# A change to a kernel

A Trainium2 kernel in Tile. Each change is traced through the code before it is run; then its result is given, and at the end why.

## The inputs

From the reference program:

~~~python
D_MODEL = 1024
BATCH = 1
SEQ = 1024
DEPTH = 2
N_META = 16
N_A_LAYERS = DEPTH // 2
N_B_LAYERS = DEPTH - N_A_LAYERS
POOL_WINDOWS = (2, 4, 8, 16)
N_POOL_GROUPS = len(POOL_WINDOWS)
POOL_GROUP_DIM = D_MODEL // N_POOL_GROUPS
HEAD_DIM = 64
N_Q_HEADS = D_MODEL // HEAD_DIM
N_KV_HEADS = max(1, N_Q_HEADS // 8)
GROUP = N_Q_HEADS // N_KV_HEADS
ATTN_DIM = N_Q_HEADS * HEAD_DIM
KV_DIM = N_KV_HEADS * HEAD_DIM
WINDOW = 128
BLOCK = 128
N_BUCKETS = 32
MAX_DISTANCE = 128
D_FF = (((8 * D_MODEL + 2) // 3 + 255) // 256) * 256
EPS = 1e-6
PAD_FRONT = (-N_META) % BLOCK
kernel_name = "yoco_pool_swa_sink_hybrid"
_drawn_inputs = setup_inputs
def setup_inputs(seed: int = 0) -> dict:
    key = jax.random.key(seed)
    ks = jax.random.split(key, 24)
    f32 = jnp.float32
    def nrm(k, shape, scale):
        return jax.random.normal(k, shape, f32) * scale
    def gain(k, shape):
        return jnp.ones(shape, f32) + 0.05 * jax.random.normal(k, shape, f32)
    return {
        "x": nrm(ks[0], (BATCH, SEQ, D_MODEL), 1.0),
        "meta_tokens": nrm(ks[1], (N_META, D_MODEL), 1.0),
        "norm_mix_pre": gain(ks[2], (DEPTH, D_MODEL)),
        "norm_mix_post": gain(ks[3], (DEPTH, D_MODEL)),
        "norm_ffn_pre": gain(ks[4], (DEPTH, D_MODEL)),
        "norm_ffn_post": gain(ks[5], (DEPTH, D_MODEL)),
        "pool_w": nrm(ks[6], (N_A_LAYERS, N_POOL_GROUPS, POOL_GROUP_DIM, POOL_GROUP_DIM), POOL_GROUP_DIM ** -0.5),
        "pool_scale": gain(ks[7], (N_A_LAYERS, D_MODEL)) + 0.05 * jax.random.normal(ks[8], (N_A_LAYERS, D_MODEL), f32),
        "kv_norm": gain(ks[9], (D_MODEL,)),
        "w_k": nrm(ks[10], (D_MODEL, KV_DIM), D_MODEL ** -0.5),
        "b_k": nrm(ks[11], (KV_DIM,), 0.02),
        "w_v": nrm(ks[12], (D_MODEL, KV_DIM), D_MODEL ** -0.5),
        "b_v": nrm(ks[13], (KV_DIM,), 0.02),
        "w_q": nrm(ks[14], (N_B_LAYERS, D_MODEL, ATTN_DIM), D_MODEL ** -0.5),
        "b_q": nrm(ks[15], (N_B_LAYERS, ATTN_DIM), 0.02),
        "w_o": nrm(ks[16], (N_B_LAYERS, ATTN_DIM, D_MODEL), ATTN_DIM ** -0.5),
        "b_o": nrm(ks[17], (N_B_LAYERS, D_MODEL), 0.02),
        "sinks": nrm(ks[18], (N_B_LAYERS, N_Q_HEADS), 0.5),
        "rel_bias": nrm(ks[19], (N_BUCKETS, N_Q_HEADS), 0.3),
        "w_gate_up": nrm(ks[20], (DEPTH, D_MODEL, 2 * D_FF), D_MODEL ** -0.5),
        "w_down": nrm(ks[21], (DEPTH, D_FF, D_MODEL), D_FF ** -0.5),
    }
def setup_inputs(seed=0):
    import zlib
    import numpy as np
    out = dict(_drawn_inputs(seed))
    spreads = {}
    factors = {'b_k': 44.238, 'b_q': 5.253, 'sinks': 8.0}
    for name, (base, spread) in spreads.items():
        noise = np.random.default_rng([zlib.crc32(name.encode()), seed]).standard_normal(out[name].shape)
        drawn = base * np.exp(spread * noise) if base else spread * noise
        out[name] = __import__('jax').numpy.asarray(drawn.astype(out[name].dtype))
    for name, factor in factors.items():
        out[name] = (out[name] * factor).astype(out[name].dtype)
    return out
~~~

## The kernel

This version passes the check below. Parts that the changes do not touch are left out, as marked.

~~~python
import math
from contextlib import ExitStack
import concourse.bass as bass
import concourse.tile as tile
from concourse import mybir
from concourse.masks import make_identity
from concourse._compat import with_exitstack
F32 = mybir.dt.float32
F32R = mybir.dt.float32r
AF = mybir.ActivationFunctionType
ALU = mybir.AluOpType
P = 128
D = 1024
NK = D // P
L = 1040
NMETA = 16
DFF = 2816
NF = DFF // P
NH = 16
EPS = 1e-6
NEG = -1.0e30
WINDOWS = (2, 4, 8, 16)
CA = ((0, 528, 264), (528, 512, 512))
CB = ((16, 512, 512), (528, 512, 512))
C3 = float(3.0 * 2.0 ** (-2.0 / 3.0))
LNA = float(math.log(2.0) / -3.0)
(V_PRE0, V_POST0, V_FPRE0, V_FPOST0, V_KV, V_PRE1, V_POST1, V_FPRE1, V_FPOST1,
 V_SCALE, V_BO, V_BQ) = (8 * i for i in range(12))
V_BK, V_BV, V_SINK, NV = 96, 97, 98, 114
EW = 368
E_FROM, E_TO = 112, 256
BW = 240
WARM = 38
BASES = (0, 240, 480, 720, 800)
SQ_BUFS = 3
TAIL_POOL = ((0, 2, 4, 6), (0, 2, 4, 6), (1, 4))
TAIL_SUMMED = (8, 0)
TAIL_LAG = (1, 5, 0)
TAIL_AHEAD = (0, 0, 1)
SQUARE_DVE = ((0, 1),)
LO_POOL = ((1, 1), (2, 1))
MBAND_ENG = 'vggg'
TAIL = (slice(0, 256), slice(256, 512))
Q_FIRST = (12, 12)
ON_DVE = ("S2", "A22")
AHEAD = 2
FILL = (0.6, 3.8, 0.4)
FILL_S = 2.0
FILL_0 = (2.0, 4.0)
@with_exitstack
def trunk(ctx, tc, x_tok, x_ch, w_gu, w_dn, w_qkv, w_o, w_pool, vecs, bias, band, mband, out):
    nc = tc.nc
    PSUM = bass.MemoryType.PSUM
    cnt = [0]
    def name(s):
        cnt[0] += 1
        return f"{s}_{cnt[0]}"
    def pool(nm, bufs, side="left", space=None):
        kw = {} if space is None else {"space": space}
        if space is None:
            kw["side"] = side
        return tc.tile_pool(name=nm, bufs=bufs, reuse_waits="tile", **kw)
    dram = ctx.enter_context(tc.tile_pool(name="dram", bufs=1, space=bass.MemoryType.DRAM))
# ... lines 64 to 69 left out
    nrp = ctx.enter_context(pool("nrp", 1))
    ctx.enter_context(tc.manual_schedule(engines={nc.tensor.engine}))
    xs, actd, held_d = {}, {}, {}
    for st in range(3):
        for c in range(2):
            xs[st, c] = dram.tile([P, NK, CA[c][1]], F32, name=f"xs{st}{c}")
    for layer, ch in enumerate((CA, CB)):
        for c in range(2):
            actd[layer, c] = dram.tile([P, NF, ch[c][1]], F32, name=f"act{layer}{c}")
        held_d[layer] = dram.tile([P, Q_FIRST[layer], 2, ch[0][1]], F32, name=f"held{layer}")
    vec = const.tile([P, NV], F32, name="vec")
    nc.sync.dma_start(vec, vecs)
    nvec = const.tile([P, NV], F32, name="nvec")
    nc.vector.tensor_scalar(nvec, vec, -1.0, None, op0=ALU.mult)
    ones = const.tile([P, P], F32, name="ones")
    nc.vector.memset(ones, 1.0 / D)
    ident = const.tile([P, P], F32, name="ident")
    make_identity(nc, ident)
    epsb = const.tile([P, 1], F32, name="epsb")
    nc.vector.memset(epsb, EPS)
    lnab = const.tile([P, 1], F32, name="lnab")
# ... lines 91 to 93 left out
    def step():
        try:
            passed.append(next(background[0]))
        except StopIteration:
            background.pop(0)
            passed.clear()
    def tick(k=1):
        for _ in range(k):
            if background:
                step()
    def drain(mark=None):
        while background and (mark is None or mark not in passed):
            step()
    def push(gen):
        background.append(gen)
        return gen
    def drain_to(gen):
        while any(g is gen for g in background):
            step()
    def lnexp_table(after):
        ld = nc.scalar.preload_act_table_set("natural_log_exp_and_others")
        if after is not None:
            tc.add_manual_dep(ld.ins, after.ins.name,
                              mybir.DependencyInfo(mybir.DependencyClass.NoSync, mybir.DependencyReason.DATA),
                              reason="table for the norm")
        return ld
    def banks_of(newbank, n, s):
        return [(newbank()[:, :s], slice(i, i + s)) for i in range(0, n, s)]
    def mm3(ps, wh, wl, xh, xl, first, last):
        for a, b, st, sp in ((wh, xh, first, False), (wh, xl, False, False), (wl, xh, False, last)):
            for t, sl in ps:
                nc.tensor.matmul(t, a, b[:, sl], start=st, stop=sp)
    def split(hi, lo, src, eng=None):
        nc.scalar.copy(hi, src)
        (eng or nc.vector).tensor_tensor(lo, src, hi.bitcast(F32), op=ALU.subtract)
    def load_w(src, gain=None, pl=None, tag="w8", eng=None):
        w = (pl or wp).tile([P, 2, 1024], F32R, tag=tag, name=name("w8"))
        raw = rawp.tile([P, 1024], F32, tag="raw", name=name("raw"))
        nc.sync.dma_start(raw, src)
        if gain is not None:
            k = gain.shape[-1]
            v = raw.rearrange("p (k n) -> p k n", k=k)
            nc.gpsimd.tensor_tensor(v, v, gain.unsqueeze(2).to_broadcast([P, k, 1024 // k]), op=ALU.mult)
        split(w[:, 0], w[:, 1], raw, eng or nc.gpsimd)
        return w
    def rstd(msrc, n, h, dst, after):
        l = tmp.tile([P, n], F32, tag="sq", name=name("l"), bufs=SQ_BUFS)
        with tc.issue_after(lnexp_table(after).ins):
            for m, sl in msrc:
                nc.scalar.activation(l[:, sl], m, AF.Ln, bias=epsb)
            nc.scalar.activation(l, l, AF.Exp, bias=lnab, scale=-0.5)
        for m, sl in msrc:
            nc.vector.scalar_tensor_tensor(out=h[:, sl], in0=m, scalar=EPS, in1=l[:, sl], op0=ALU.add, op1=ALU.mult)
        nc.vector.tensor_tensor(h, h, l, op=ALU.mult)
        nc.vector.scalar_tensor_tensor(out=dst, in0=h, scalar=-C3, in1=l, op0=ALU.add, op1=ALU.mult)
    def mean_bc(ps, src, first=True, last=True):
        for t, sl in ps:
            mi = nc.tensor.matmul(t, ones, src[:, sl], start=first, stop=last)
        return mi
    class Squares:
        def __init__(self, n, s, newbank, eng=None, summed=None):
            self.n, self.s, self.newbank, self.eng = n, s, newbank, eng
            self.summed = (NK if summed is None else summed) if eng is not None else 0
            self.acc = tmp.tile([P, n], F32, tag="acc", name=name("acc"))
            self.k, self.wait, self.ps = 0, [], None
        def add(self, src):
            if self.summed and self.k == 0:
                nc.scalar.activation(self.acc, src, AF.Square)
            else:
                q = tmp.tile([P, self.n], F32, tag="sq", name=name("sq"), bufs=SQ_BUFS)
                nc.scalar.activation(q, src, AF.Square)
                if self.k < self.summed:
                    self.eng.tensor_tensor(self.acc, self.acc, q, op=ALU.add)
                else:
                    self.wait.append((q, self.k))
# ... lines 169 to 171 left out
        def start(self):
            if self.ps is None:
                self.ps = banks_of(self.newbank, self.n, self.s)
                if self.summed:
                    self.mi = mean_bc(self.ps, self.acc, True, self.summed == NK)
        def pop(self):
            self.start()
            q, k = self.wait.pop(0)
            self.mi = mean_bc(self.ps, q, k == 0, k == NK - 1)
        def mean(self):
            self.start()
            while self.wait:
                self.pop()
            return self.ps, self.mi, self.acc
    def whole(hi, lo):
        return lambda m: (hi[:, m], lo[:, m])
    def halves(t0, t1):
        return lambda m: ((t0, t1)[m // 4][:, m % 4], (t0, t1)[m // 4][:, 4 + m % 4])
    def split_x(dst, m, src, gpre, hi_eng="a"):
        hi, lo = dst(m)
        if gpre is None:
            if hi_eng == "v":
                nc.vector.tensor_copy(hi, src)
            else:
                nc.scalar.copy(hi, src)
            nc.vector.tensor_tensor(lo, src, hi.bitcast(F32), op=ALU.subtract)
        else:
            g = vec[:, gpre + m:gpre + m + 1]
# ... lines 200 to 203 left out
            nc.vector.scalar_tensor_tensor(out=lo, in0=src, scalar=g, in1=hi.bitcast(F32),
                                           op0=ALU.mult, op1=ALU.subtract)
    def follow(ins, prev):
        if prev is not None:
            tc.add_manual_dep(ins.ins, prev.ins.name,
                              mybir.DependencyInfo(mybir.DependencyClass.NoSync, mybir.DependencyReason.DATA),
                              reason="order of the blocks")
    def post_norm(sq, lag, y, cols, gpost, xsrc, xdst, pre_nr=None, nr_out=None, dst=None, gpre=None,
# ... lines 212 to 215 left out
        ps, mi, h = sq.mean()
        R = nrp.tile([P, n], F32, tag="R", name=name("R"))
        if pre_nr is None:
            rstd(ps, n, h, R, mi)
        else:
# ... lines 221 to 223 left out
            mi = nc.vector.tensor_tensor(R, R, pn, op=ALU.mult)
            rstd([(R, slice(0, n))], n, h, R, mi)
            nc.vector.tensor_tensor(R, R, pn, op=ALU.mult)
        for _ in range(lag_r):
# ... lines 228 to 231 left out
        prev, xl, late = None, {}, []
        op = ALU.subtract if pre_nr is None else ALU.add
        pairs = [(k, k + 4) if comb else (2 * k, 2 * k + 1) for k in range(4)]
        sl = [slice(a, b + 1, b - a) for a, b in pairs]
        def finish(z):
            k, i = divmod(z, 2)
# ... lines 238 to 246 left out
            if nr_out is not None:
                sq2.add(x)
            if i:
                nc.sync.dma_start(xdst[:, sl[k], cols], xl[k])
# ... lines 251 to 253 left out
        for z in range(NK):
            k, i = divmod(z, 2)
            m = pairs[k][i]
            if i == 0:
                if res is None:
                    xl[k] = xlp.tile([P, 2, n], F32, tag="xl", name=name("xl"))
# ... lines 260 to 281 left out
    def combine(k, x, gpre, n, X, x0):
        n0 = x0.shape[-1]
        g1 = xlp.tile([P, 2, n0], F32, tag="xl", name=name("g1"))
        g0 = xlp.tile([P, 2, n0], F32, tag="xl", name=name("g0"))
# ... lines 286 to 292 left out
        def out(w, src):
            split(X[w][:, k], X[w][:, 4 + k], src)
        nc.vector.tensor_tensor(g0[:, 0], g1[:, 0], g0[:, 0], op=ALU.subtract)
        out("T1", g0[:, 0])
        nc.vector.tensor_tensor(g1[:, 0], g1[:, 1], g1[:, 0], op=ALU.subtract)
        out("T3", g1[:, 0])
        out("B22", g1[:, 1])
        nc.vector.tensor_tensor(g1[:, 1], g1[:, 1], g0[:, 0], op=ALU.subtract)
        out("T2", g1[:, 1])
        nc.vector.tensor_tensor(g0[:, 1], g0[:, 1], g1[:, 1], op=ALU.subtract)
        out("T4", g0[:, 1])
    def load_x(dst, src, n, gpre, hi_eng="a"):
        for m in range(NK):
            if m % 2 == 0:
                xl = xlp.tile([P, 2, n], F32, tag="xl", name=name("xl"))
                nc.sync.dma_start(xl, src[:, m:m + 2])
            split_x(dst, m, xl[:, m % 2], gpre, hi_eng)
            yield
    def newbig(n, dt=F32R):
        return big.tile([P, NK, n], dt, tag="big", name=name("big"))
    def nr_tile(store, c, n):
        def f():
            store[c] = nrp.tile([P, n], F32, tag=f"nr{c}", name=name("nr"))
            return store[c]
        return f
    def gate_up(layer, chunks, X, nr, bank, extra, before, finish):
# ... lines 319 to 321 left out
        ring = [wp.tile([P, 2, 2, 512], F32R, tag="w8", name=name("ring")) for _ in range(4)]
        slots = [t[:, i] for t in ring for i in range(2)]
        def sv(t):
            return t[:, :n0].rearrange("p (a b) -> p a b", a=ns)
        def prod(b, w, x, first):
            for k in range(4):
                for z, (i, j) in enumerate(((0, 0), (0, 1), (1, 0))):
                    for a in range(ns):
                        nc.tensor.matmul(b[:, a, :s], w[:, i, k * P:k * P + P], X[x][:, 4 * j + k, a * s:a * s + s],
                                         start=first and k == 0 and z == 0, stop=k == 3 and z == 2,
                                         skip_group_check=not first)
                if k % 2:
                    tick()
        def raw_block(q, k2):
            raw = rawp.tile([P, 1024], F32, tag="raw", name=name("raw"))
            nc.sync.dma_start(raw, w_gu[layer, q, k2])
            return raw
        def gate0(b, t):
            nc.vector.tensor_tensor(sv(t), b[:, :, :s], sv(nr[0]), op=ALU.mult)
            nc.scalar.activation(t, t, AF.Silu, scale=-1.0)
# ... lines 342 to 344 left out
        def fetch(q, k2):
            if q < NF:
                if q % 2 == 0:
                    held_raw[q, k2] = raw_block(q, k2)
                else:
                    held_raw[q, k2] = more[:, k2]
                    nc.sync.dma_start(more[:, k2], w_gu[layer, q, k2])
        def raws(q):
            Q = blocks[q]
            if Q.w is None:
                G, U = held_raw.pop((q, 0)), held_raw.pop((q, 1))
                s1, s2 = (tmp.tile([P, 512], F32, tag="sq", name=name(x), bufs=SQ_BUFS) for x in ("s1", "s2"))
                A11, A12, A21, A22 = G[:, :512], G[:, 512:], U[:, :512], U[:, 512:]
                v(s1, A21, A22, op=ALU.add)
                v(A21, A11, A21, op=ALU.subtract)
                v(s2, A22, A21, op=ALU.subtract)
                Q.w = {"A11": A11, "A12": A12, "A22": A22, "S1": s1, "S2": s2, "S3": A21}
            return Q.w
        def operand(q, what):
            src = what() if callable(what) else raws(q)["S2" if what == "S4" else what]
            w = slots[count[0] % len(slots)]
            count[0] += 1
            split(w[:, 0], w[:, 1], src, nc.vector if what in ON_DVE else nc.gpsimd)
            if what == "S2":
                v(src, raws(q)["A12"], src, op=ALU.subtract)
            if what == ("A12" if q >= nfirst else "S2"):
                fetch(q + 2, 0)
            elif what == "A22":
                fetch(q + 2, 1)
            return w
        v = nc.vector.tensor_tensor
        count = [0]
        def run(jobs):
            ready = []
            for t, (_, _, job) in enumerate(jobs):
                while len(ready) < min(len(jobs), t + len(slots) - 1):
                    q, what, _ = jobs[len(ready)]
                    ready.append(operand(q, what))
                job(ready[t])
        def first(qs):
            jobs = []
            def p1(q):
                def job(w):
                    Q = blocks[q] = Block()
                    Q.b = bank()
                    prod(Q.b, w, "B11", True)
                    Q.s1 = tmp.tile([P, n0], F32, tag="tmp", name=name("s1"))
                    nc.scalar.copy(sv(Q.s1), Q.b[:, :, :s])
                    nc.sync.dma_start(held_d[layer][:, q, 0], Q.s1)
                return job
            def p2(q):
                def job(w):
                    Q = blocks[q]
                    prod(Q.b, w, "B21", False)
                    if q == 0:
                        finish()
                    t0 = tmp.tile([P, n0], F32, tag="tmp", name=name("t0"))
                    gate0(Q.b, t0)
                    nc.sync.dma_start(held_d[layer][:, q, 1], t0)
                return job
# ... lines 405 to 410 left out
            def weights(t):
                if t % 2 == 0:
                    pair[0] = rawp.tile([P, 2, 512], F32, tag="raw", name=name("raw"))
                    for i in range(2):
                        q, half, _ = jobs[t + i]
                        nc.sync.dma_start(pair[0][:, i], w_gu[layer, q, 0, :, 512 * half:512 * half + 512])
                return pair[0][:, t % 2]
            return [(q, lambda t=t: weights(t), job) for t, (q, half, job) in enumerate(jobs)]
        def steps(q):
            Q = blocks[q] = Block()
            Q.w, full = None, q >= Q_FIRST[layer]
            def held():
                Q.st = xlp.tile([P, 2, n0], F32, tag="xl", name=name("st"))
                Q.s1, Q.t0 = Q.st[:, 0], Q.st[:, 1]
            def p6(w):
                if not full:
                    held()
                    nc.sync.dma_start(Q.st, held_d[layer][:, q])
                Q.u2 = tmp.tile([P, n0], F32, tag="acc", name=name("u2"))
                Q.u3 = tmp.tile([P, n0], F32, tag="tmp", name=name("u3"))
                Q.b2 = bank()
                prod(Q.b2, w, "T2", True)
                v(sv(Q.u2), Q.b2[:, :, :s], sv(Q.s1), op=ALU.add)
            def p1(w):
                held()
                Q.b1 = bank()
                prod(Q.b1, w, "B11", True)
                nc.scalar.copy(sv(Q.s1), Q.b1[:, :, :s])
            def p2(w):
                prod(Q.b1, w, "B21", False)
                gate0(Q.b1, Q.t0)
            def p5(w):
                Q.b3 = bank()
                prod(Q.b3, w, "T1", True)
                v(sv(Q.u3), Q.b3[:, :, :s], sv(Q.u3), op=ALU.add)
            def p7(w):
                prod(Q.b2, w, "T3", False)
                v(sv(Q.u3), Q.b2[:, :, :s], sv(Q.s1), op=ALU.add)
            def p4(w):
                prod(Q.b2, w, "T4", False)
                v(sv(Q.s1), Q.b2[:, :, :s], sv(Q.s1), op=ALU.add)
                v(Q.s1, Q.s1, Q.t0, op=ALU.mult)
                nc.sync.dma_start(ad[0][:, q], Q.s1)
            def p3(w):
                prod(Q.b3, w, "B22", False)
                v(sv(Q.u2), Q.b3[:, :, :s], sv(Q.u2), op=ALU.add)
                t1, a1 = Q.u2[:, :n1], Q.u3[:, :n1]
                nc.gpsimd.tensor_tensor(t1, t1, nr[1], op=ALU.mult)
                nc.scalar.activation(t1, t1, AF.Silu, scale=-1.0)
                v(a1, a1, t1, op=ALU.mult)
                nc.sync.dma_start(ad[1][:, q], a1)
# ... lines 462 to 472 left out
        more = wp.tile([P, 2, 1024], F32, tag="w8", name=name("more"))
# ... lines 474 to 485 left out
    def down(layer, chunks, passes, newd, wd, a2, ar, done):
        z = [0]
        def wt():
            z[0] += 1
            return (wd if z[0] % 3 == 0 else wp).tile([P, 2, 1024], F32R, tag="w8", name=name("w8"))
        for c, cols, ms, late, latek in passes:
# ... lines 492 to 494 left out
            def mm(m, k):
                if m not in held:
                    held[m] = banks_of(newd, n, s)
                a, w = kept[k]
                o = (m - ms[0]) * P
                mm3(held[m], w[:, 0, o:o + P], w[:, 1, o:o + P], a[:, 0], a[:, 1], k == 0, k == NF - 1)
            for k in range(NF):
                nw = len(ms) * P
                w = wt()
                raw = rawp.tile([P, nw], F32, tag="raw", name=name("raw"))
                nc.sync.dma_start(raw, w_dn[layer, k * P:(k + 1) * P, ms[0] * P:ms[0] * P + nw])
                split(w[:, 0, :nw], w[:, 1, :nw], raw, nc.gpsimd)
                a = a2.tile([P, 2, n], F32R, tag="a2", name=name("a2"))
                at = ar.tile([P, n], F32, tag="ar", name=name("ar"))
# ... lines 509 to 523 left out
    def newbank():
        return cur["bank"]()
    y1p = pool("y1A", 1, "right")
    y1pool = y1p.__enter__()
    with pool("y0A", 1, "right") as y0pool, pool("wdA", 2, "right") as wd, pool("actA", 2) as actp, \
            pool("ppaA", 4, space=PSUM) as ppa, pool("ppdA", 4, space=PSUM) as ppd:
        def newa():
            return ppa.tile([P, 512], F32, tag="a", name=name("a"))
        def newd():
            return ppd.tile([P, 512], F32, tag="d", name=name("d"))
        cur["bank"] = newd
        lnexp_table(None)
        warm = newa()
        for i in range(WARM):
            nc.tensor.matmul(warm[:, :P], ones, ones, start=True, stop=True)
        E = actp.tile([P, 4, EW], F32R, tag="act", name="E")
        nb = 4 * (E_TO - E_FROM)
        first = y0pool.tile([P, nb + 2048], F32, tag="y", name="first")
        Ef = first[:, :nb].rearrange("p (g n) -> p g n", g=4)
        xtb = first[:, nb:].rearrange("p (i n) -> p i n", i=2)
        nc.gpsimd.memset(E.bitcast(F32), 0.0)
        E0 = xlp.tile([P, 4, BW], F32R, tag="xl", name="E0")
        nc.vector.memset(E0.bitcast(F32), 0.0)
        xta = y1pool.tile([P, 4, 1024], F32, tag="y", name="xta")
        M, xb, xt, ph, plo = [], {}, {}, {}, {}
        def token_load(i, h):
            k = 2 * i + h
            t0 = BASES[i] - NMETA + P * h
            xt[i, h] = raw = xta[:, k % 6] if k % 6 < 4 else xtb[:, k % 6 - 4]
            if t0 < 0:
                nc.vector.memset(raw[:NMETA], 0.0)
                nc.sync.dma_start(raw[NMETA:], x_tok[:P - NMETA, :])
            else:
                nc.sync.dma_start(raw, x_tok[t0:t0 + P, :])
        def token_block(i, h):
            xb[i, h] = (wd if i == 0 else wp).tile([P, 2, 1024], F32R, tag="w8", name=name("xr"))
            hi, lo = xb[i, h][:, 0], xb[i, h][:, 1]
            raw = xt[i, h]
            sc = const.tile([P, 4], F32, tag="sc", name=name("sc"), bufs=4)
            if (i, h) in SQUARE_DVE:
                nc.vector.tensor_tensor_reduce(out=hi, in0=raw, in1=raw, scale=1.0, scalar=0.0, op0=ALU.mult,
                                               op1=ALU.add, accum_out=sc[:, 0:1])
            else:
                nc.scalar.activation(hi, raw, AF.Square, accum_out=sc[:, 0:1])
            nc.vector.tensor_scalar(sc[:, 1:2], sc[:, 0:1], 1.0 / D, EPS, op0=ALU.mult, op1=ALU.add)
            nc.scalar.activation(sc[:, 2:3], sc[:, 1:2], AF.Ln)
            nc.scalar.activation(sc[:, 2:3], sc[:, 2:3], AF.Exp, bias=lnab, scale=-0.5)
            nc.vector.tensor_tensor(sc[:, 1:2], sc[:, 1:2], sc[:, 2:3], op=ALU.mult)
            nc.vector.tensor_tensor(sc[:, 1:2], sc[:, 1:2], sc[:, 2:3], op=ALU.mult)
            nc.vector.scalar_tensor_tensor(out=sc[:, 3:4], in0=sc[:, 1:2], scalar=-C3, in1=sc[:, 2:3],
                                           op0=ALU.add, op1=ALU.mult)
            if (i, h) in LO_POOL:
                nc.vector.tensor_scalar(raw, raw, sc[:, 3:4], None, op0=ALU.mult)
# ... lines 577 to 579 left out
            nc.vector.scalar_tensor_tensor(out=lo, in0=raw, scalar=sc[:, 3:4], in1=hi.bitcast(F32),
                                           op0=ALU.mult, op1=ALU.subtract)
        def band_window(i, ticks=False):
            o0, o1 = BASES[i], BASES[i] + BW
            if i == 4:
                o0 += BW - (o1 - BASES[i - 1] - BW)
            for cb in range(NK):
                g, cs = cb // 2, slice(cb * P, (cb + 1) * P)
                ps = newd()[:, :BW]
                terms = []
# ... lines 590 to 592 left out
                if i == 0:
                    x0 = xb[0, 0]
                    terms += [(x0[:32, 0, cs], M[g][:, 0]), (x0[:32, 1, cs], M[g][:, 0]), (x0[:32, 0, cs], M[g][:, 1])]
                for z, (a, b) in enumerate(terms):
                    nc.tensor.matmul(ps, a, b, start=z == 0, stop=z == len(terms) - 1)
                for c in range(2):
                    a, b = max(o0, CA[c][0]), min(o1, CA[c][0] + CA[c][1])
                    if a < b:
                        sl = slice(a - CA[c][0], b - CA[c][0])
                        split(ph[c][:, cb, sl], plo[c][:, cb, sl], ps[:, a - BASES[i]:b - BASES[i]])
                if ticks:
                    tick()
        def pool_linear(c, ph, plo, y, wps, sq):
            _, n, s = CA[c]
            for m in range(NK):
                g, nb = m // 2, m % 2
                ps = banks_of(newa, n, s)
                for kc in range(2):
                    o = ((g % 2) * 2 + kc) * 256 + nb * P
                    w = wps[g // 2]
                    mm3(ps, w[:, 0, o:o + P], w[:, 1, o:o + P], ph[:, 2 * g + kc], plo[:, 2 * g + kc],
                        kc == 0, kc == 1)
                for t, sl in ps:
                    nc.scalar.activation(y[:, m, sl], t, AF.Copy, scale=vec[:, V_SCALE + m:V_SCALE + m + 1])
                sq.add(y[:, m])
                tick()
        for h in range(2):
            token_load(0, h)
        nc.sync.dma_start(Ef, band)
        for q in range(2):
            mf = xlp.tile([32, 2, 2, BW], F32, tag="xl", name=name("mf"))
            nc.sync.dma_start(mf, mband[:, 2 * q:2 * q + 2])
            for g in range(2):
                mr = tmp.tile([32, 2, BW], F32R, tag=("tmp", "acc")[q], name=name("mr"))
# ... lines 627 to 654 left out
        y0 = y0pool.tile([P, NK, 528], F32, tag="y", name="yp0")
        sq = Squares(528, 264, newa, nc.gpsimd)
        pool_linear(0, ph[0], plo[0], y0, wps, sq)
        X = {"B11": newbig(528), "B21": newbig(528)}
        chain[0] = push(post_norm(sq, 4, y0, slice(0, 528), V_POST0, x_ch[:, :, 0:528], xs[0, 0], None,
                                  nr_tile(nr, 0, 528), halves(X["B11"], X["B21"]), V_FPRE0, bank2=newbank, lag_r=5,
                                  lag2=12, hi_eng="v"))
        band_window(3, True)
        band_window(4, True)
        y1 = y1pool.tile([P, NK, 512], F32, tag="y", name="yp1")
# ... lines 665 to 668 left out
    with pool("x2A", 1, "right") as p2, pool("x1A", 1, "right") as p1, pool("x3A", 1, "right") as p3, \
            pool("pguA", 4, space=PSUM) as pgu:
        def bank_a():
            return pgu.tile([P, 2, 512], F32, tag="g", name=name("g"))
        cur["bank"] = lambda: bank_a()[:, 0]
        for t, pl in (("T2", p2), ("T1", p1), ("T3", p3)):
            X[t] = pl.tile([P, NK, 528], F32R, tag="x", name=name(t))
        X["B22"], X["T4"] = newbig(528), newbig(528)
        chain[1] = push(post_norm(sq, 4, y1, slice(0, 512), V_POST0, x_ch[:, :, 528:], xs[0, 1], None,
                                  nr_tile(nr, 1, 512), None, V_FPRE0, pace=4, comb=(X, xs[0, 0])))
        gate_up(0, CA, X, nr, bank_a, lambda: y1pool.tile([P, 4096], F32R, tag="y", name="extra"),
                lambda: None, lambda: drain_to(chain[0]))
    y1p.__exit__(None, None, None)
    with pool("arA", 3, "right") as ar, pool("a2A", 4, "right") as a2, pool("wdA2", 2, "right") as wd, \
            pool("pdnA", 8, space=PSUM) as pdn:
        def newd():
            return pdn.tile([P, 512], F32, tag="d", name=name("d"))
        cur["bank"] = newd
        def done_a(c, cols, ms, held):
            n = CA[c][1]
# ... lines 689 to 697 left out
            for m in ms:
                for i, (t, sl) in enumerate(held[m]):
                    if (m + i) % 2:
                        nc.vector.tensor_copy(y[:, m, sl], t)
                    else:
                        nc.scalar.copy(y[:, m, sl], t)
            for m in ms:
                sqa[c].add(y[:, m])
            if c == 0 and ms[-1] == NK - 1:
                xa[0] = (newbig(n), newbig(n))
                chain[2] = push(post_norm(sqa[0], 1, y, slice(0, n), V_FPOST0, xs[0, 0], xs[1, 0], nr[0],
                                          nr_tile(nra, 0, n), whole(*xa[0]), lag2=100, pace=2))
        down(0, CA, ((0, slice(0, 528), range(4), 0, 1), (0, slice(0, 528), range(4, 8), 0, 1),
                     (1, slice(0, 512), range(8), 2, 3)), newd, wd, a2, ar, done_a)
        drain("x")
    wpb = []
    with pool("wdB", 2, "right") as wd, pool("wpb", 1, "right") as wpb_, pool("att", 2) as att, pool("pp_mm", 3, space=PSUM) as pp_mm, pool("pp_o", 1, space=PSUM) as pp_o, \
# ... lines 715 to 717 left out
        def bank(tag):
            return banks[tag].tile([P, 512], F32, tag=tag, name=name(tag))
        def spare(z):
            return wpb[0] if z else wp
        def newmm():
            return bank("mm")
        def newt():
            return bank("t")
        cur["bank"] = newt
        sqa[1].newbank = newmm
        background.append(post_norm(sqa[1], 2, ya_ffn[1], slice(0, 512), V_FPOST0, xs[0, 1], xs[1, 1], nr[1],
                                    nr_tile(nra, 1, 512), lag2=6))
        KK = big.tile([P, 2, 2, L], F32R, tag="big", name="KK")
        V = att.tile([P, 2, 2, 6 * P], F32R, tag="V", name="V", bufs=1)
        w_order = []
        def w_load():
            if w_order:
                src, g = w_order.pop(0)
                w_ahead.append(load_w(src, None if g is None else vec[:, g:g + NK], wd))
        def w_next():
            w = w_ahead.pop(0)
            w_load()
            return w
        def kv_evac(c, which, i, ps):
            t0, n, s = CA[c]
            sl = slice(i * s, (i + 1) * s)
            gsl = slice(t0 + i * s, t0 + (i + 1) * s)
            if which == 0:
                t = tmp.tile([P, s], F32, tag="tmp", name=name("kt"))
                nc.vector.tensor_tensor(t, ps, nra[c][:, sl], op=ALU.mult)
                nc.vector.tensor_scalar(t, t, nvec[:, V_BK:V_BK + 1], 0.125, op0=ALU.add, op1=ALU.mult)
                for kv in range(2):
                    src = t[64 * kv:64 * kv + 64]
                    own = KK[64 * kv:64 * kv + 64, kv, 0, gsl]
                    nc.scalar.copy(own, src)
                    nc.scalar.copy(KK[64 - 64 * kv:128 - 64 * kv, kv, 0, gsl], src)
                    for q in range(2):
                        nc.vector.tensor_tensor(KK[64 * q:64 * q + 64, kv, 1, gsl], src, own.bitcast(F32),
                                                op=ALU.subtract)
            else:
                if i == 0:
                    vts[c] = att.tile([P, n], F32, tag="vt", name=name("vt"), bufs=1)
                vT = vts[c]
                nc.vector.tensor_tensor(vT[:, sl], ps, nra[c][:, sl], op=ALU.mult)
                nc.scalar.activation(vT[:, sl], vT[:, sl], AF.Identity, scale=-1.0, bias=vec[:, V_BV:V_BV + 1])
        def kv_proj(c):
            t0, n, s = CA[c]
            hi, lo = xa[c]
            held = []
            for which in range(2):
                w = kvw[c, which] if c == 0 else w_next()
                for i in range(n // s):
                    sl = slice(i * s, (i + 1) * s)
                    ps = bank("s" if c == 0 and which == 0 else "mm")[:, :s]
                    for k in range(NK):
                        mm3([(ps, slice(0, s))], w[:, 0, k * P:(k + 1) * P], w[:, 1, k * P:(k + 1) * P],
                            hi[:, k, sl], lo[:, k, sl], k == 0, k == NK - 1)
                        if c == 0 and (2 * which + i, k) == (1, 1):
                            drain_to(chain[2])
                        if k % 4 == 3 and k < NK - 1:
                            yield 12 * s * 0.00042
                    held.append((c, which, i, ps))
                    while held and c in nra:
                        kv_evac(*held.pop(0))
                    yield 12 * s * 0.00042
        vts = {}
        def v_block(c, j):
            a = 0 if j == 0 else NMETA + P * (j - 1)
            rows = NMETA if j == 0 else P
            r = 64 + P * (j % 5)
            ps = bank("t")
            nc.tensor.transpose(ps[:rows, :P], vts[c][:, a - CA[c][0]:a - CA[c][0] + rows], ident)
            pv = ps[:rows, :P].rearrange("p (k d) -> p k d", k=2)
            hv = V[:rows, :, 0, r:r + 64]
            nc.scalar.copy(hv, pv)
            nc.vector.tensor_tensor(V[:rows, :, 1, r:r + 64], pv, hv.bitcast(F32), op=ALU.subtract)
        units = [(c, hg) for c in range(2) for hg in range(4)]
        nu = len(units)
        qs, os_, ya, bs, st, sqo = {}, {}, {}, {}, {}, {}
        def q_proj(u):
            c, hg = units[u]
            hi, lo = xa[c]
            o = NMETA if c == 0 else 0
            sl = slice(o, o + 512)
            q = None
            for j in range(2):
                w = w_next()
                ps = bank("mm")
                for k in range(NK):
                    mm3([(ps, slice(0, 512))], w[:, 0, k * P:(k + 1) * P], w[:, 1, k * P:(k + 1) * P], hi[:, k, sl],
                        lo[:, k, sl], k == 0, k == NK - 1)
                    if k % 2 and k < NK - 1:
                        yield 1.28
                t = tmp.tile([P, 512], F32, tag="tmp", name=name("qt"))
                nc.vector.tensor_tensor(t, ps, nra[c][:, sl], op=ALU.mult)
                if q is None:
                    qs[u] = q = spare(u in (2, 4, 6)).tile([P, 4, 512], F32R, tag="w8", name=name("qs"))
                m = 2 * hg + j
                for e in range(2):
                    hs, ls = slice(64 * e, 64 * e + 64), slice(64 - 64 * e, 128 - 64 * e)
                    nb = nvec[hs, V_BQ + m:V_BQ + m + 1]
                    nc.scalar.activation(q[hs, 2 * j + e], t[hs], AF.Identity, bias=nb)
                    nc.vector.scalar_tensor_tensor(out=q[ls, 2 * j + e], in0=t[hs], scalar=nb,
                                                   in1=q[hs, 2 * j + e].bitcast(F32), op0=ALU.add, op1=ALU.subtract)
                yield 1.28
        def o_proj(u):
            c, hg = units[u]
            if hg == 0:
                ya[c] = newbig(512, F32)
            o, y = os_[u], ya[c]
            if hg == 3:
                sqo[c] = Squares(512, 512, newmm, nc.vector)
            for half in range(2):
                w = w_next()
                for i in range(4):
                    m = 4 * half + i
                    ps = bank("mm")
                    for j in range(2):
                        ws = slice((4 * j + i) * P, (4 * j + i + 1) * P)
                        mm3([(ps, slice(0, 512))], w[:, 0, ws], w[:, 1, ws], o[:, 0, j], o[:, 1, j], j == 0, j == 1)
                    if hg == 0:
                        nc.scalar.activation(y[:, m], ps, AF.Identity, bias=vec[:, V_BO + m:V_BO + m + 1])
                    else:
                        nc.vector.tensor_tensor(y[:, m], ps, y[:, m], op=ALU.add)
                    if hg == 3:
                        sqo[c].add(y[:, m])
                    yield 1.28
            if u == 3:
                background.append(post_norm(sqo[0], 2, ya[0], slice(0, 512), V_POST1, *res[0], None,
                                            nr_tile(nr, 0, 512), lag2=20))
        def window(blk):
            u, b = divmod(blk, 4)
            c, hg = units[u]
            g = 4 * c + b
            q0 = NMETA + P * g
            w0, nw = (0, 144) if g == 0 else (q0 - P, 256)
            return u, b, c, hg, g, w0, nw
        def scores(blk):
            u, b, c, hg, g, w0, nw = window(blk)
            kv = hg // 2
            q, bt = qs[u], bs[u]
            p = att.tile([P, 4, 257], F32, tag="p", name=name("p"), bufs=AHEAD + 1)
            sm = att.tile([P, 3, 4], F32, tag="sm", name=name("sm"), bufs=4)
            nm, su, ri = (sm[:, i] for i in range(3))
            nsk = nvec[:, V_SINK + 4 * hg:V_SINK + 4 * hg + 4]
            nc.scalar.copy(p[:, :, nw], nsk)
            for j in range(2):
                ps = bank("s")
                for e in range(2):
                    hd = 2 * j + e
                    for hl in range(2):
                        nc.tensor.matmul(ps[:, 256 * e:256 * e + nw], q[:, hd, P * b:P * b + P],
                                         KK[:, kv, hl, w0:w0 + nw], start=hl == 0, stop=hl == 1)
                for e in range(2):
                    hd = 2 * j + e
                    nc.vector.tensor_tensor_reduce(out=p[:, hd, :nw], in0=ps[:, 256 * e:256 * e + nw],
                                                   in1=bt[:, hd, 256 - nw:], scale=-1.0,
                                                   scalar=nsk[:, hd:hd + 1], op0=ALU.add, op1=ALU.min,
                                                   accum_out=nm[:, hd:hd + 1])
            for hd in range(4):
                nc.scalar.activation(p[:, hd, :nw + 1], p[:, hd, :nw + 1], AF.Exp, bias=nm[:, hd:hd + 1], scale=-1.0,
                                     accum_out=su[:, hd:hd + 1])
            nc.vector.reciprocal(ri, su)
            st[blk] = [p, ri]
        def diagonal(blk):
            dg = tmp.tile([P, 4, P], F32, tag="sq", name=name("dg"), bufs=SQ_BUFS)
            for hd in range(4):
                nc.scalar.activation(dg[:, hd], ident, AF.Copy, scale=st[blk][1][:, hd:hd + 1])
            st[blk][1] = dg
        def probs_t(blk):
            u, b, c, hg, g, w0, nw = window(blk)
            p, dg = st.pop(blk)
            pT = (wpb[0] if wpb else wp).tile([P, 2, 2, 512], F32R, tag="pT" if wpb else "w8", name=name("pT"))
            for k, (r, o) in enumerate(((nw - P, 0), (P, nw - P))):
                ps = bank("t")
                for i, hd in enumerate((0, 2, 1, 3)):
                    nc.tensor.matmul(ps[:r, i * P:(i + 1) * P], p[:, hd, o:o + r], dg[:, hd], start=True, stop=True)
                split(pT[:r, 0, k], pT[:r, 1, k], ps[:r])
            st[blk] = pT
        def weighted(blk):
            u, b, c, hg, g, w0, nw = window(blk)
            kv = hg // 2
            pT = st.pop(blk)
            po = bank("o")
            i = 0
            for k in range(2):
                r = (nw - P, P)[k]
                vb = (g + k) % 5
                for e in range(2):
                    vo = 64 + P * vb if e == 0 else P * vb
                    es_ = slice(256 * e, 256 * e + 256)
                    for vh, ph_ in ((0, 0), (0, 1), (1, 0)):
                        nc.tensor.matmul(po[:, :256], V[:r, kv, vh, vo:vo + P], pT[:r, ph_, k, es_],
                                         start=i == 0, stop=i == 11)
                        i += 1
            if b == 0:
                os_[u] = spare(u == 7).tile([P, 2, 2, 512], F32R, tag="w8", name=name("oT"))
            o = os_[u]
            pv = po[:, :256].rearrange("p (j t) -> p j t", j=2)
            hv = o[:, 0, :, P * b:P * b + P]
            nc.scalar.copy(hv, pv)
            nc.vector.tensor_tensor(o[:, 1, :, P * b:P * b + P], pv, hv.bitcast(F32), op=ALU.subtract)
        res = [(xs[1, 0][:, :, NMETA:], xs[2, 0][:, :, NMETA:]), (xs[1, 1], xs[2, 1])]
        fillers = []
        credit = [0.0]
        def fill(t):
            credit[0] += t
            while credit[0] > 0 and fillers:
                try:
                    credit[0] -= next(fillers[0])
                    tick()
                except StopIteration:
                    fillers.pop(0)
            credit[0] = min(credit[0], 0.0)
        def bias_load(u):
            bs[u] = att.tile([P, 4, 256], F32, tag="bias", name=name("bias"))
            hg = units[u][1]
            nc.sync.dma_start(bs[u], bias[:, 4 * hg:4 * hg + 4, :])
        bias_load(0)
        bias_load(1)
        order = {0: ("q1", "q2"), 1: ("q3", "o0"), 2: ("k1", "q4", "o1"), 3: ("q5", "o2"), 4: ("q6", "o3"),
                 5: ("q7", "o4"), 6: ("o5",), 7: ("o6",)}
        for f in [f for u in range(nu) for f in order[u]] + ["o7"]:
            hg = units[int(f[1])][1]
            for i in range(2):
                w_order.append({"q": (w_qkv[2 * hg + i], V_PRE1), "o": (w_o[2 * hg + i], None),
                                "k": (w_qkv[8 + i], V_KV)}[f[0]])
        w_load()
        def first_v():
            for hl in range(2):
                nc.gpsimd.memset(V[:, :, hl].rearrange("p k (a b) -> p k a b", b=P)[:, :, :, 0:64].bitcast(F32), 0.0)
            for j, t in enumerate(q_proj(0)):
                if 0 < j < 6:
                    v_block(0, j - 1)
                yield t
        fillers += [kv_proj(0), first_v()]
        fill(1000)
        fillers.append(q_proj(1))
        fill(FILL_0[0])
        scores(0)
        fill(FILL_0[1])
# ... lines 959 to 962 left out
        for u in range(nu):
            for b in range(4):
# ... lines 965 to 977 left out
                if blk == 28:
                    drain()
                    X = {"B11": newbig(512), "B21": newbig(512)}
# ... lines 981 to 996 left out
    with pool("x2B", 1, "right") as p2, pool("x1B", 1, "right") as p1, pool("x3B", 1, "right") as p3, \
            pool("x4B", 1, "right") as p4, pool("pguB", 8, space=PSUM) as pgu:
        def bank_b():
            return pgu.tile([P, 1, 512], F32, tag="g", name=name("g"))
        cur["bank"] = lambda: bank_b()[:, 0]
        for t, pl in (("T2", p2), ("T1", p1), ("T3", p3), ("T4", p4)):
            X[t] = pl.tile([P, NK, 512], F32R, tag="x", name=name(t))
        X["B22"] = newbig(512)
        sqo[1].newbank = newbank
        chain[1] = push(post_norm(sqo[1], 2, ya[1], slice(0, 512), V_POST1, *res[1], None, nr_tile(nr, 1, 512),
                                  None, V_FPRE1, bank2=newbank, pace=4, comb=(X, res[0][1])))
        gate_up(1, CB, X, nr, bank_b, lambda: newbig(512).rearrange("p a b -> p (a b)"),
                lambda: None, lambda: None)
    with pool("arB", 3, "right") as ar, pool("a2B", 4, "right") as a2, pool("wdB2", 2, "right") as wd, \
            pool("pdnB", 8, space=PSUM) as pdn:
        def newd():
            return pdn.tile([P, 512], F32, tag="d", name=name("d"))
        cur["bank"] = newd
        yb, rx, sqb = {}, {}, {}
        def done_b(c, cols, ms, held):
# ... lines 1017 to 1021 left out
            parts = (cols,) if c == 0 else TAIL
            for j, part in enumerate(parts):
                i, n = c + j, part.stop - part.start
                if i not in sqb:
                    sqb[i] = Squares(n, n, newbank, nc.vector if i < 2 else nc.gpsimd, (8, 4, 4)[i])
                for m in ms:
# ... lines 1028 to 1030 left out
                    else:
                        nc.scalar.copy(y[:, m, part], t[:, part])
                    sqb[i].add(y[:, m, part])
                if ms[-1] == NK - 1:
                    background.append(post_norm(sqb[i], TAIL_LAG[i], y, part, V_FPOST1, None, o, nr[c], res=rx[c],
                                                on_pool=TAIL_POOL[i], ahead=TAIL_AHEAD[i]))
            if c and ms[-1] == NK - 1:
                drain()
        down(1, CB, ((0, slice(0, 512), range(8), 0, 1), (1, slice(0, 512), range(4), 0, 1),
                     (1, slice(0, 512), range(4, 8), 0, 1)), newd, wd, a2, ar, done_b)
        drain()
def _bucket(d):
    if d < 16:
        return d
    v = math.log(d / 16.0) / math.log(8.0) * 16.0
    return min(31, 16 + int(v))
def _shape_constants():
    import numpy as np
    band = np.zeros((P, 4, E_TO - E_FROM), np.float32)
    mband = np.zeros((32, 4, 2, BW), np.float32)
    for gi, w in enumerate(WINDOWS):
        for t in range(P):
            x = P + t - NMETA - E_FROM
            band[t, gi, x:x + w] = -1.0 / w
            band[t, gi, x] += 1.0
        more = np.zeros((32, BW), np.float64)
# ... lines 1057 to 1065 left out
def kernel(**inputs):
# ... lines 1067 to 1069 left out
    I = {k: np.asarray(v) for k, v in inputs.items()}
    c = np.ascontiguousarray
    hs = np.concatenate([I["meta_tokens"], I["x"][0]], axis=0)
    band, mband = _shape_constants()
    def col(v):
        return v.reshape(-1, P).T
    vecs = np.concatenate(
        [col(I["norm_mix_pre"][0]), col(I["norm_mix_post"][0]), col(I["norm_ffn_pre"][0]), col(I["norm_ffn_post"][0]),
         col(I["kv_norm"]), col(I["norm_mix_pre"][1]), col(I["norm_mix_post"][1]), col(I["norm_ffn_pre"][1]),
         col(I["norm_ffn_post"][1]), col(I["pool_scale"][0]), col(I["b_o"][0]), col(I["b_q"][0]),
         col(I["b_k"]), col(I["b_v"]), np.tile(I["sinks"][0][None, :], (P, 1))], axis=1)
    def kblocks(w):
        n = w.shape[1] // P
        return c(w.reshape(NK, P, n, P).transpose(2, 1, 0, 3).reshape(n, P, NK * P))
# ... lines 1084 to 1090 left out
    bk = np.array([_bucket(int(v)) for v in range(P)])[np.clip(d, 0, P - 1)]
    bias = np.where(ok[:, None, :], I["rel_bias"][bk].transpose(0, 2, 1), np.float32(NEG))
    arrays = {
        "x_tok": hs, "x_ch": hs.T.reshape(NK, P, L).transpose(1, 0, 2), "w_gu": w_gu, "w_dn": I["w_down"],
        "w_qkv": w_qkv, "w_o": w_o, "w_pool": w_pool, "vecs": vecs, "bias": bias, "band": band,
        "mband": mband,
    }
    arrays = {k: c(v, dtype=np.float32) for k, v in arrays.items()}
    nc = _bacc.Bacc("TRN2", target_bir_lowering=False, num_devices=1)
    args = [nc.dram_tensor(k, v.shape, mybir.dt.from_np(v.dtype), kind="ExternalInput").ap() for k, v in arrays.items()]
    args.append(nc.dram_tensor("out", (P, NK, 1024), F32, kind="ExternalOutput").ap())
# ... lines 1102 to 1107 left out
~~~

## The check

Each version is built for the chip and then run in the instruction-level simulator with its race detector on. The run must end, and the outputs must be finite and agree with the reference within bounds. A version can fail by a data race, a semaphore race, a deadlock, NaN or inf, wrong values, a read of memory that it has not written, or a refusal by the build. The simulator fills memory that was never written with NaN and refuses most reads of bytes that still belong to an earlier tile. Tile gives a tile its slot at its first write; tiles of one tag take their slots in the order in which the code first writes them, while other ready work may be reordered; a deadlock over slots is found when the kernel is built. The race detector takes semaphore waits and drains, with what follows from them, as order. Queue order serves between TensorE's matmuls and transposes, except in the row-tile case below; on another engine it does not order a compute instruction's write after an earlier compute instruction's read, whatever the distance. It also counts as data races, when nothing orders them, two engines on one PSUM bank and 32-partition quadrant, reads included; two matmuls from different row tiles of one tiling mode into one bank and quadrant; and two Pool instructions in which different Q7 cores both read or both write the same 16 partitions, the cores being counted from each operand's start partition. A wait on an engine's compute instruction covers its earlier compute instructions. Most reads of SBUF or PSUM bytes last written under another tensor's name are refused, padding included.

## Change 1, to the kernel above

~~~diff
--- before.py
+++ after.py
@@ -813,12 +813,10 @@
                 if q is None:
                     qs[u] = q = spare(u in (2, 4, 6)).tile([P, 4, 512], F32R, tag="w8", name=name("qs"))
                 m = 2 * hg + j
-                for e in range(2):
-                    hs, ls = slice(64 * e, 64 * e + 64), slice(64 - 64 * e, 128 - 64 * e)
-                    nb = nvec[hs, V_BQ + m:V_BQ + m + 1]
-                    nc.scalar.activation(q[hs, 2 * j + e], t[hs], AF.Identity, bias=nb)
-                    nc.vector.scalar_tensor_tensor(out=q[ls, 2 * j + e], in0=t[hs], scalar=nb,
-                                                   in1=q[hs, 2 * j + e].bitcast(F32), op0=ALU.add, op1=ALU.subtract)
+                nb = nvec[:, V_BQ + m:V_BQ + m + 1]
+                nc.scalar.activation(q[:, j], t, AF.Identity, bias=nb)
+                nc.vector.scalar_tensor_tensor(out=q[:, 2 + j], in0=t, scalar=nb, in1=q[:, j].bitcast(F32),
+                                               op0=ALU.add, op1=ALU.subtract)
                 yield 1.28
         def o_proj(u):
             c, hg = units[u]
@@ -864,10 +862,10 @@
             for j in range(2):
                 ps = bank("s")
                 for e in range(2):
-                    hd = 2 * j + e
-                    for hl in range(2):
-                        nc.tensor.matmul(ps[:, 256 * e:256 * e + nw], q[:, hd, P * b:P * b + P],
-                                         KK[:, kv, hl, w0:w0 + nw], start=hl == 0, stop=hl == 1)
+                    hs = slice(64 * e, 64 * e + 64)
+                    for z, (ql, kl) in enumerate(((0, 0), (0, 1), (1, 0))):
+                        nc.tensor.matmul(ps[:, 256 * e:256 * e + nw], q[hs, 2 * ql + j, P * b:P * b + P],
+                                         KK[hs, kv, kl, w0:w0 + nw], start=z == 0, stop=z == 2)
                 for e in range(2):
                     hd = 2 * j + e
                     nc.vector.tensor_tensor_reduce(out=p[:, hd, :nw], in0=ps[:, 256 * e:256 * e + nw],
~~~

### Trace

1. The diff, hunk by hunk.
- Hunk 1, `q_proj`: the loop over `e` goes. One ScalarE Identity writes `q[:, j]` (the hi part) and one VectorE `scalar_tensor_tensor` writes `q[:, 2 + j]` (the lo part), both over 128 partitions. It touches `q` ([P, 4, 512] F32R, tag "w8", name "qs"), `t` (tag "tmp") and column `V_BQ + m` of `nvec`. No pool, tag or shape changes.
- Hunk 2, `scores`: each `e` gets three matmuls instead of two. Their operands are `q[hs, 2 * ql + j, ...]` and `KK[hs, kv, kl, ...]` on 64 partitions starting at `64 * e`. It touches the PSUM tile `ps = bank("s")`, columns `256 * e` to `256 * e + nw`, and the `start`/`stop` flags.

2. The new layout of `q`. For `j = 0` slots 0 (hi) and 2 (lo) are written; for `j = 1` slots 1 and 3. Each write covers partitions 0-127 and columns 0-511. Partitions 0-63 of `t` hold head `2 * j` of the group and partitions 64-127 hold head `2 * j + 1`, as the old code's `t[hs]` going to slot `2 * j + e` shows. After both trips of `j` all four slots are written whole under the name "qs", so no byte that `scores` reads from `q` is left unwritten.

3. Are the operands of hunk 1 legal? `t`, `q` and `nvec` are all SBUF. `in0=t`, `in1=q[:, j]` and the pointer scalar `nb` all start at partition 0, so the two SBUF inputs start in one quadrant and their start partitions agree. `nb` is [128, 1] fp32; `m = 2 * hg + j` runs 0 to 7 and `V_BQ` is 88, so columns 88 to 95 lie below `V_BK = 96`. The VectorE read of `q[:, j]` follows the ScalarE write of the same tile, a read after write that Tile orders with a semaphore. The first write to `q` is still the activation of `j = 0`, right after the `tile()` call, so the order of first writes in tag "w8" is what it was. Hunk 1 is sound.

4. Do the indices of hunk 2 pick the right data? With `j = 0, e = 0`: `hs = 0:64`, and `(ql, kl)` gives slots 0, 0, 2 against `kl` 0, 1, 0, that is hi·Khi, hi·Klo, lo·Khi for head 0. With `j = 1, e = 1`: `hs = 64:128`, slots 1, 1, 3, head 3, which matches `hd = 2 * j + e` in the reduce below. In `kv_evac`, `own = KK[64 * kv:64 * kv + 64, kv, 0, gsl]` and the second `nc.scalar.copy` into `KK[64 - 64 * kv:128 - 64 * kv, kv, 0, gsl]` put Khi on both halves, and `for q in range(2)` puts Klo on both. Either half of `KK` therefore holds the full key for `kv`. Both operands of a matmul start at the same partition, 0 or 64.

5. Is the precision still enough? The old pair of 128-row matmuls summed four products, lo·Klo included. The new three leave that one out, the product of two residuals. `mm3` lists the same three terms, `(wh, xh)`, `(wh, xl)`, `(wl, xh)`. The dropped term is second order in the rounding residual of the float32r copy, so a miss of the bounds from this cause is unlikely.

6. Columns and flags, by block. Block 0 has `g = 0`, `w0 = 0`, `nw = 144`: outputs are columns 0-143 and 256-399. Block 5 has `u = 1, b = 1, g = 1`, `q0 = 144`, `w0 = 16`, `nw = 256`: columns 0-255 and 256-511. Block 31 has `g = 7`, `q0 = 912`, `w0 = 784`, ending at 1040, which equals `L`. The tile is [P, 512] fp32, 2048 bytes a partition, one bank. Can the `start` of `e = 1` spoil the sum of `e = 0`? The Trainium skill, "PSUM — Partial Sum Buffer", states that a first matmul clears the written-bits of the bank and leaves the data. The `e = 0` group issues all three matmuls before `e = 1` starts and no later matmul touches its columns, so in issue order the sums survive.

7. Which row tiles do the six matmuls use? Before the change both operands spanned 128 partitions and every score matmul used the whole array. Now `e = 0` reads partitions 0-63 and `e = 1` reads 64-127. The Trainium skill, "TensorE: Matmul & The Clock Gate", states that the row position of a tile follows the partition at which `lhsT` and `rhs` start, and that matmuls in distinct row groups run concurrently. So `e = 0` sits at row 0 and `e = 1` at row 64, both 64 rows by 128 columns: two row tiles of one tiling mode.

8. Where do they write? The stationary operand has 128 columns, `P * b:P * b + P`, so each output covers PSUM partitions 0-127, all four quadrants. `ps = bank("s")` stands outside `for e in range(2)`, so both row tiles target one tile, one bank. Disjoint columns do not separate them: by the Trainium skill, "PSUM — Partial Sum Buffer", different row tiles cannot access one bank at once, software has to synchronise them, and on trn2 such a pair raised the collision error.

9. Does anything order the `z == 2` matmul of `e = 0` before the `z == 0` matmul of `e = 1`? They are neighbours on TensorE, with no `fill`, `tick` or other instruction between them in `scores`. The `tensor_tensor_reduce` reads come in a separate `for e` loop after all six matmuls, so no wait on VectorE falls in between. Waits for `q` or `KK` name ScalarE and VectorE writers, which do not depend on the `e = 0` matmuls. Tile gives two TensorE instructions queue order only, and the check does not accept queue order across row tiles. The pair is unordered, on the same bank and quadrants, at `scores(0)`, `j = 0`, and again for every `j` of every block.

10. Remaining places. The reduce reads `ps` after both groups; Tile orders two engines on one bank, which closes that read. SBUF and PSUM use do not change. The main loop that calls `scores` for later blocks is partly left out; the call `scores(0)` is printed.

11. Weighing. Layout, coverage, operand legality and flags hold, and no space grows, so the build has no printed cause to refuse. The one fault is the pair of steps 7 to 9, present on every schedule and named by the check as a data race. It is met at the first `scores(0)`, before any output is compared. The forecast is a data race on the "s" bank between the row tiles at 0 and 64.

Verdict before the run: it fails with a data race (chance of passing: 4 in 100).

### Result

The version failed with a data race.

~~~text
PsumBankConflict: PSUM bank conflict (core 0): PE WRITE(s_789_8731) and the earlier PE WRITE(s_789_8731) both use PSUM bank 4, partitions 0-31, and nothing orders them: the earlier instruction is PE instruction #5821 and engine PE is only synchronized with PE instructions through #5780. PSUM collision: two Tensor Engine matmuls from different row tiles (stationary operands at SBUF partitions 0 and 64, tiling mode 64x128) write the same PSUM bank quadrant (partitions 0-127 and 0-127) without ordering. The PE array runs different row tiles of one tiling mode concurrently; on trn2 this is NRT error 1004 (PSUM_COLLISION) at 4 or more fp32 columns per matmul and silently wrong sums at 1-2 columns.
Prior Instruction I-8734 :  PE Matmult wait:S[DVE_49]>=681 out=[dt.float32@s_789_8731_set:[[512, 128], [1, 144]]] in=[dt.float32r@KK_8399_set:[[4160, 64], [1, 144]], dt.float32r@qs_770_8633_set+1024:[[2048, 64], [1, 128]]] start_tensor_calc=False stop_tensor_calc=True tile_size=(64, 128) tile_position=(0, 0) 
Current Instruction I-8735 :  PE Matmult out=[dt.float32@s_789_8731_set+256:[[512, 128], [1, 144]]] in=[dt.float32r@KK_8399_set+266240:[[4160, 64], [1, 144]], dt.float32r@qs_770_8633_set+131072:[[2048, 64], [1, 128]]] start_tensor_calc=True stop_tensor_calc=False tile_size=(64, 128) tile_position=(64, 0) 
~~~

## Trying a fix

Steps 7 to 9 found it: I-8734 (tile_position (0, 0)) ends `e = 0` and I-8735 (64, 0) starts `e = 1`, both on s_789_8731, bank 4. One cure is to give each row tile its own bank. Making `e` the outer loop gives that with two "s" tiles per block, as before.

~~~diff
--- before.py
+++ after.py
@@ -860,14 +860,14 @@
             nsk = nvec[:, V_SINK + 4 * hg:V_SINK + 4 * hg + 4]
             nc.scalar.copy(p[:, :, nw], nsk)
-            for j in range(2):
+            for e in range(2):
                 ps = bank("s")
-                for e in range(2):
-                    hs = slice(64 * e, 64 * e + 64)
+                hs = slice(64 * e, 64 * e + 64)
+                for j in range(2):
                     for z, (ql, kl) in enumerate(((0, 0), (0, 1), (1, 0))):
-                        nc.tensor.matmul(ps[:, 256 * e:256 * e + nw], q[hs, 2 * ql + j, P * b:P * b + P],
+                        nc.tensor.matmul(ps[:, 256 * j:256 * j + nw], q[hs, 2 * ql + j, P * b:P * b + P],
                                          KK[hs, kv, kl, w0:w0 + nw], start=z == 0, stop=z == 2)
-                for e in range(2):
+                for j in range(2):
                     hd = 2 * j + e
-                    nc.vector.tensor_tensor_reduce(out=p[:, hd, :nw], in0=ps[:, 256 * e:256 * e + nw],
+                    nc.vector.tensor_tensor_reduce(out=p[:, hd, :nw], in0=ps[:, 256 * j:256 * j + nw],
                                                    in1=bt[:, hd, 256 - nw:], scale=-1.0,
                                                    scalar=nsk[:, hd:hd + 1], op0=ALU.add, op1=ALU.min,
~~~

All six matmuls into one "s" tile now start at partition `64 * e`, so one row tile writes it. A later tile in that slot waits for the VectorE reduces, which waited for those matmuls. Tile count and columns stay, and `hd = 2 * j + e` still picks the matching head, bias and sink. The risks left are a value fault that the race hid, such as the dropped lo·Klo term, and an unprinted reader of `qs`; both look small. Chance of passing: 90 in 100.

The patched version passed the check.

The run confirms that the data race is gone and that no second fault stood behind it in this check; the patched version was not run on a chip. The patch cures the fault, since each "s" tile now has a single row tile. The number of "s" slots is set in lines that are left out, so separate banks are not shown by the printed code; they are not needed either, since in a shared slot the wait for the reduces orders the two row tiles. The row tile now changes once in a block, where change 1 changed it three times. No hunk was tested alone, and no other printed place needs mending.

## Why change 1 failed

The deciding rule is in the message and in step 8: different row tiles of one tiling mode must not write one bank and quadrant unsynchronised, even at disjoint columns. The original kernel also shared one "s" tile between `e = 0` and `e = 1`, but its operands spanned 128 partitions, one row tile, where queue order suffices. A chip would meet the fault too: for 4 or more fp32 columns the message gives error 1004, and here there are 144 (not run).

The trace in hindsight. Steps 7 to 9 decided the case, and they hold. Step 5 was an estimate, with no figure for the float32r residual; the patched version keeps the three terms and the new `q_proj` layout and passes, which settles steps 2 to 5 for the simulator's check only. Step 9's claim for later blocks rests on the partly left-out main loop, as step 10 noted; the printed `scores(0)` was enough. No second fault was named.

To carry over. When a change cuts matmul operands from 128 partitions to slices that start at different partitions, such as 0 and 64, list the PSUM bank and quadrants that each slice writes. Where such slices of one tiling mode write the same bank and quadrant, disjoint columns and TensorE queue order do not separate the row tiles; separate PSUM tiles, or a wait or an explicit drain between them, do.
